# A change to a kernel

A Trainium2 kernel in raw Bass. Each change is traced through the code before it is run; then its result is given, and at the end why.

## The inputs

From the reference program:

~~~python
D_MODEL = 1024
BATCH = 1
SEQ = 1024
DEPTH = 1
CHUNK = 64
D_POOL = D_MODEL // 2
POOL_WINDOWS = (2, 4, 8, 16)
POOL_GROUPS = len(POOL_WINDOWS)
POOL_GC = D_POOL // POOL_GROUPS
D_MLSTM = D_MODEL // 2
N_HEADS = 4
HEAD_DIM = D_MLSTM // N_HEADS
CONV_K = 4
N_GROUPS = 4
EXPERTS_PER_GROUP = 8
N_EXPERTS = N_GROUPS * EXPERTS_PER_GROUP
TOP_K = 2
D_EXPERT = D_MODEL // 2
MOE_BLOCK = 128
EPS = 1e-6
SPLIT_SIZES = (D_POOL, D_MLSTM, D_MLSTM, D_MLSTM, D_MLSTM, N_HEADS, N_HEADS, D_MODEL, D_MODEL)
N_IN = sum(SPLIT_SIZES)
DEPTH_2 = 2
D_INNER = 2 * D_MODEL
N_BRANCH = 4
BRANCH_W = D_INNER // N_BRANCH
HGRN_HEADS = 4
RET_HEADS = 4
RET_DECAY_EXP0 = 5.0
ROPE_BASE = 10000.0
SSM_HEAD_DIM = 64
SSM_HEADS = BRANCH_W // SSM_HEAD_DIM
SSM_GROUPS = 2
SSM_STATE = 128
SSM_CONV = 4
SSM_CONV_CH = BRANCH_W + 2 * SSM_GROUPS * SSM_STATE
SSM_DT_MIN = 0.001
SSM_DT_MAX = 0.1
GLA_HEADS = 4
GLA_KEY_W = BRANCH_W // 2
GLA_LOWRANK = 16
GLA_GATE_TEMP = 16.0
def setup_inputs(seed=0):
    out = dict(first_inputs(seed))
    for name, value in second_inputs(seed + 1).items():
        if name != "x":
            out[name + "_2"] = value
    return out
def setup_inputs(seed=0):
    import zlib
    import numpy as np
    out = dict(_drawn_inputs(seed))
    spreads = {}
    factors = {'b_rg': 8.0, 'ssm_a_log_2': 3.661, 'ssm_d_2': 8.0, 'ssm_norm_g_2': 2.908}
    for name, (base, spread) in spreads.items():
        noise = np.random.default_rng([zlib.crc32(name.encode()), seed]).standard_normal(out[name].shape)
        drawn = base * np.exp(spread * noise) if base else spread * noise
        out[name] = jnp.asarray(drawn.astype(out[name].dtype))
    for name, factor in factors.items():
        out[name] = (out[name] * factor).astype(out[name].dtype)
    return out
~~~

## The kernel

This version passes the check below. Parts that the changes do not touch are left out, as marked.

~~~python
from contextlib import ExitStack
import numpy as np
import concourse.bass as bass
from concourse import mybir
F32 = mybir.dt.float32
F32R = mybir.dt.float32r
I32 = mybir.dt.int32
U32 = mybir.dt.uint32
ALU = mybir.AluOpType
ACT = mybir.ActivationFunctionType
AX = mybir.AxisListType.X
EPS = 1e-6
# ... lines 13 to 18 left out
C_PCNT, C_PM, C_EPS, C_LNS, C_END = 952, 1016, 1018, 1019, 1020
P1 = {"g_mix": 0, "g_ffn": 8, "g_final": 16, "g_head": 24, "pscale": 28, "convq": 32, "convk": 48, "b_i": 64, "b_f": 65}
# ... lines 21 to 24 left out
SHARED = {
    "gate_rows": "rows fabs flog fcum ig_rel wi_log em_log kw_log sp_log m_scan fmix lb_dif vec",
# ... lines 27 to 32 left out
    "routing": "first_scale route router diag_g row_scale logits gates dest block_e n_blocks tab_ix tab_gate hot",
# ... lines 34 to 55 left out
class Marks:
    def __init__(self):
        self.sem, self.n, self.place, self.dry = {}, {}, {}, True
    def up(self, signal, *key, by=1):
        name = HOME.get(signal, signal)
        n = self.n[name] = self.n.get(name, 0) + by
        assert not self.dry or (signal,) + key not in self.place
        self.place[(signal,) + key] = n
        return self.sem.get(name), by
    def at(self, signal, *key):
        if self.dry:
            return None, 1
        return self.sem[HOME.get(signal, signal)], self.place[(signal,) + key]
# ... lines 69 to 97 left out
def mm3(t, o, l, r, st, sp):
    t.matmul(o, l[0], r[0], start=st, stop=False)
    t.matmul(o, l[0], r[1], start=False, stop=False)
    return t.matmul(o, l[1], r[0], start=False, stop=sp)
def step_all(*gens):
    for g in gens:
# ... lines 104 to 111 stand in the diff
            alive = next(prep, 0) is None
            done_p += 1
    while alive:
        alive = next(prep, 0) is None
def build(nc, d, out):
    ctx = ExitStack()
    with ctx:
# ... lines 119 to 134 left out
        CT = sb("CT", [128, C_END])
        RM = sb("RM", [128, 1024])
        LM = sb("LM", [128, 7 * 64], I32)
        PV = sb("PV", [128, P1N + 2 * P2N])
        SM = sb("SM", [128, 256])
# ... lines 140 to 151 left out
        up, at = marks.up, marks.at
# ... lines 153 to 171 left out
        ident = CT[:, C_ID:C_ID + 128]
        ones = CT[:, C_ONE:C_ONE + 128]
        posm = CT[:, C_POSM:C_POSM + 128]
        negm = CT[:, C_NEGM:C_NEGM + 128]
        strict = CT[:, C_STR:C_STR + 128]
        iota = CT[:, C_IOTA:C_IOTA + 128]
        eps = CT[:, C_EPS:C_EPS + 1]
        ident8 = CT[0:8, C_ID:C_ID + 8]
        cact = MD[:, 64:72]
        def pick(h, n, m=128):
            return CT[0:n, C_ID + h:C_ID + h + 1].broadcast_to([n, m])
        def p1(nm, i=0):
            c = P1[nm] + i
            return PV[:, c:c + 1]
        def p2(layer, nm, i=0, n=1):
            c = P1N + layer * P2N + P2[nm] + i
            return PV[:, c:c + n]
# ... lines 189 to 201 left out
        def scalar_squares(a, U):
# ... lines 203 to 205 left out
            for k in range(2):
                free(a, wa, "sq", tag, k)
                for i in range(2):
                    a.wait_ge(*at("yz", U, k, i))
                    a.activation(half(tl("sq", tag, k), i), half(tl("y", U, k), i), ACT.Square).then_inc(*up("squared", tag, k, i))
# ... lines 211 to 256 left out
        def scalar_square(a, tag, k, i):
            if k % 2 == 0:
                free(a, wa, "sq", tag, i, k // 2)
            a.activation(square_of(tag, k, i), X[:, k, token_half(i)], ACT.Square).then_inc(*up("squared", tag, k, i))
# ... lines 261 to 290 left out
        GAIN = SM[:, 32:40]
        INPUT_GAIN = SM[:, 40:48]
        EPS2 = SM[:, 48:49]
        def vector_gains(v):
            g = PV[:, P1["g_final"]:P1["g_final"] + 8]
# ... lines 296 to 301 left out
        def scalar_chunk_square(a, c):
            free(a, wa, "sq", "mid", c)
            a.wait_ge(*at("x_moe", c, 1))
            a.activation(c8(tl("sq", "mid", c)), X[:, :, c * 128:(c + 1) * 128], ACT.Square).then_inc(*up("squared", "mid", c))
# ... lines 306 to 364 left out
        def moe_plan():
# ... lines 366 to 380 left out
            wa.give(("R",), ("gates",), ("stg", 7, 1))
# ... lines 382 to 460 left out
            for room, base in ((loose, 10), (rounds, 0)):
                for n, ends in room.free:
                    if n >= base:
                        for i in range(2):
                            wa.free.append((pair_tile[room is rounds, n] + i, ends))
# ... lines 466 to 575 left out
        def views():
# ... lines 577 to 589 left out
            RT.update(GT=r3[:, 0:16].rearrange("p (k c) -> p k c", k=2), ex=r3[:, 16:24], den=r3[:, 24:32],
                      cnt=r3[:, 32:64].bitcast(I32), pad=r3[:, 64:96], pend=r3[:, 96:128], poff=r3[:, 128:160],
                      sh=r3[:, 160:176].bitcast(I32), jb=r3[:, 176:192], pb=r3[:, 192:208], far=r3[:, 208:240],
                      BI=SM[:, 144:160].bitcast(I32), DS=SM[:, 192:208], DI=SM[:, 208:224].bitcast(I32),
                      NBK=SM[:, 225:226].bitcast(I32), TI=tab[:, 0:48].bitcast(I32), tab=tab)
            return RT
        def moe_sync(s):
            def load_piece(key, src):
                free(s, loose, *key)
                s.dma_start(raw_piece(*key), src).then_inc(*up(piece_sem(*key), *key, by=16))
# ... lines 600 to 636 left out
        def vector_router(v):
            w = tl("wrt")[:, 0:288].rearrange("p (k n) -> p k n", n=36)
            g = PV[:, P1["g_ffn"]:P1["g_ffn"] + 8]
# ... lines 640 to 642 left out
        def vector_diagonal(v, n):
            g = PV[:, P1["g_ffn"] + 4 * n:P1["g_ffn"] + 4 * n + 4]
# ... lines 645 to 692 left out
        def moe_scalar(a):
            V = views()
            def row(c):
# ... lines 696 to 706 left out
                a.dma_start(h2d[c * 128:(c + 1) * 128, :], tl("stg", c)).then_inc(*up(f"h2_out{c // 2}", c, by=16))
# ... lines 708 to 727 left out
            def close(j):
# ... lines 729 to 736 left out
                a.dma_start(ybd[j * 128:(j + 1) * 128, :], yb).then_inc(*up(f"yb_out{j % 2}", j, by=16))
# ... lines 738 to 782 left out
        def moe_tensor(t):
# ... lines 784 to 819 left out
            def hidden(j, between=None):
# ... lines 821 to 823 left out
                for k in range(8):
# ... lines 825 to 833 left out
                    if k == 3:
                        o.then_inc(*up("gu_half", j))
                        if between is not None:
# ... lines 837 to 888 left out
        def moe_gpsimd(g):
# ... lines 890 to 893 left out
            def block(j):
# ... lines 895 to 897 left out
                g.indirect_dma_start(out=tl("xr", j), out_offset=None, in_=h2d, in_offset=bass.IndirectOffsetOnAxis(
                    ap=V["TI"][:, j:j + 1].bitcast(U32), axis=0)).then_inc(*up(gsem(j), "xr", j, by=16))
# ... lines 900 to 919 left out
        def moe_vector(v):
# ... lines 921 to 985 left out
            v.tensor_tensor(GT[:, 1, :], GT[:, 0, :], ex, ALU.mult).then_inc(*up("gates"))
# ... lines 987 to 1032 left out
            v.wait_ge(*at("gates"))
# ... lines 1034 to 1068 left out
                v.tensor_tensor(hid, hid, ps("up", j), ALU.mult).then_inc(*up("hid", j))
# ... lines 1070 to 1117 left out
        KIND = "ssgghhhhrrrr"
# ... lines 1119 to 1198 left out
        def plan_split(layer, n):
            m, _, c0, last = TILE[layer][n]
            for part in range(1 if c0 is not None else 2):
# ... lines 1202 to 1206 left out
        def scalar_split(a, layer, n):
            m, _, c0, _ = TILE[layer][n]
            a.wait_ge(*at(raw_sem(layer, m), layer, m))
            for part in range(1 if c0 is not None else 2):
                free(a, wss, "ws", layer, n, part)
            a.activation(parts(layer, n)[0], raw_of(layer, n), ACT.Copy).then_inc(*up("w_hi", layer, n))
        def vector_split(v, layer, n):
            hi, lo = parts(layer, n)
            v.wait_ge(*at("w_hi", layer, n))
            v.tensor_tensor(lo, raw_of(layer, n), hi.bitcast(F32), ALU.subtract).then_inc(*up("w_lo", layer, n))
        def sync_raw(s, layer, m):
            src = SRC[layer][m][0]
            free(s, raws, "raw", layer, m)
            s.dma_start(raw(layer, m)[:, 0:src.shape[1]], src).then_inc(*up(raw_sem(layer, m), layer, m, by=16))
# ... lines 1221 to 1268 left out
        def vector_next(v, U, nm):
            layer, n = number(U, nm)
            if n < LAST[layer]:
                vector_split(v, layer, n + 1)
# ... lines 1273 to 1329 left out
        def sync_emit(s, U, n, ready):
            i = BRANCH[U % 12] + n
            if i not in (6, 7):
                s.wait_ge(*at(*ready))
                s.dma_start(yd[U // 12, i * 128:(i + 1) * 128, :], tl("y", U, n)).then_inc(*up(f"y{i}", U // 12, "store", by=16))
# ... lines 1335 to 1356 left out
        def tensor_states(t, U):
            t.wait_ge(*at("copied", "v", owner(U), 3))
            for i in range(2):
                free(t, banks, "kv", U, i)
                t.wait_ge(*at("turned", U, i))
                for c in range(4 * i, min(4 * i + 4, 7)):
                    for n in range(count(U)):
                        rows = head_rows(U, n)
                        o = t.matmul(ps("kv", U, i)[rows, (c % 4) * 128:(c % 4) * 128 + 128], c8(tl("KE", U))[:, c, rows], val(U, n, c),
# ... lines 1366 to 1386 left out
        def tensor_outputs(t, U, n, qd, masked):
            P, s, rows = tl("P", U, n), tl("s", U), head_rows(U, n)
# ... lines 1389 to 1394 left out
            for i in range(2):
                t.wait_ge(*at("state", U, 3 + 3 * i))
                for j in range(4):
                    c = 4 * i + j
                    if c:
                        o = t.matmul(ps("o", U, n, i)[:, j * 128:(j + 1) * 128], c8(s)[rows, c, :], c8(qd)[rows, c, :], start=False,
                                     stop=j == 3)
                o.then_inc(*up("o_mm", U, n, i))
        def scalar_outputs(a, U, n):
            free(a, wa, "osq", U, n)
            for i in range(2):
                a.wait_ge(*at("o_mm", U, n, i))
                a.activation(half(tl("osq", U, n), i), ps("o", U, n, i), ACT.Square).then_inc(*up("osq", U, n, i))
# ... lines 1408 to 1548 left out
        def tensor_decay(t, U):
# ... lines 1550 to 1555 left out
            for c in range(8):
                for n in N:
                    rows = head_rows(U, n)
                    for b in range(0, 128, 32):
                        o = t.matmul(ps("base", U, n)[b:b + 32, c * 32:(c + 1) * 32], c8(k)[rows, c, b:b + 32], c8(q)[rows, c, b:b + 32],
# ... lines 1561 to 1563 left out
            def products(l):
# ... lines 1565 to 1569 left out
                for c in range(8):
                    for n in N:
                        rows = head_rows(U, n)
                        chunk = c8(E)[rows, c, :]
                        keys = chunk if l else c8(k)[rows, c, :]
# ... lines 1575 to 1620 left out
        def vector_decay(v, U):
# ... lines 1622 to 1631 left out
            def products(l):
                B, h = 2 << l, 1 << l
                for n in N:
                    pv = tl("P", U, n).rearrange("p (c j b) -> p c j b", c=8, b=B)[:, :, :, h:B]
# ... lines 1636 to 1639 left out
                    v.copy_predicated(pv, mv, bv).then_inc(*up("placed", U, l, n))
# ... lines 1641 to 1685 left out
        def plan_prep_h(U):
# ... lines 1687 to 1693 left out
            next(q)
# ... lines 1695 to 1698 left out
            next(q)
# ... lines 1700 to 1712 left out
        def scalar_prep_h(a, U):
# ... lines 1714 to 1723 left out
            next(q)
# ... lines 1725 to 1731 left out
            next(q)
# ... lines 1733 to 1737 left out
            next(gate)
# ... lines 1739 to 1741 left out
            next(gate)
# ... lines 1743 to 1845 left out
        def sync_prep_r(s, U):
            if PLACE[U % 12] == 0:
                for n in range(4):
                    free(s, wa, "rc", U // 12, n)
                for n in range(4):
                    s.dma_start(tl("rc", U // 12, n), d["rot"][n]).then_inc(*up("rc_in", U // 12, n, by=16))
# ... lines 1852 to 1932 left out
        M = "m"
        NL = len(SRC[M])
        def tile_no(nm):
            return NO[M, nm]
# ... lines 1937 to 1967 left out
                wa.give(("h", M, j), ("h_lo", M, 2 * j + 1, 1))
            wa.give(("zero",), ("zeroed",))
        def start_slot(nm, k):
            return half(tl(nm, M, k // 2), k % 2)
        def mixer_start_sync(s):
            def x_half(i):
                for k in range(8):
                    s.dma_start(X[:, k, i * 512:(i + 1) * 512], d["xT"][k * 128:(k + 1) * 128, i * 512:(i + 1) * 512]).then_inc(
# ... lines 1976 to 1983 stand in the diff
            for dst, nm in ((RM, "rm"), (LM, "lm")):
                s.dma_start(dst[:, :], d[nm]).then_inc(*up("masks", nm, by=16))
            s.dma_start(MD[:, 64:72], d["cT"]).then_inc(*up("c_in", by=16))
        def mixer_start_tensor(t):
            for i in range(2):
# ... lines 1989 to 1999 left out
        first_scale = SM[:, 192:200]
        def mixer_start_scalar(a):
            def gained(k, i):
                a.wait_ge(*at(x_sem(k, i), "x_in", i))
                a.activation(HH[:, k, i * 512:(i + 1) * 512], X[:, k, i * 512:(i + 1) * 512], ACT.Identity,
                             scale=p1("g_mix", k)).then_inc(*up("xg_hi", k, i))
            def square(k, i):
                if i:
                    a.wait_ge(*at("sq_summed", M, k, 0))
                a.activation(start_slot("sq", k), X[:, k, i * 512:(i + 1) * 512], ACT.Square).then_inc(*up("squared", M, k, i))
# ... lines 2010 to 2012 left out
                a.activation(r, ps("rms", M, i), ACT.Ln, scale=1.0 / 1024, bias=eps).then_inc(*up("rms_ln", M, i))
                a.wait_ge(*at("rms_ln", M, i))
                a.activation(r, r, ACT.Exp, scale=-0.5).then_inc(*up("rms", M, i))
            def round_(k, i):
                hs = slice(i * 512, (i + 1) * 512)
# ... lines 2018 to 2024 stand in the diff
                square(k, 0)
            for k in range(8):
                gained(k, 1)
            scalar_split(a, M, 1)
            for k in range(8):
                square(k, 1)
            root(0)
            for k in range(8):
                round_(k, 0)
            root(1)
# ... lines 2035 to 2040 stand in the diff
                for j in range(3):
                    free(a, wa, "mv", 0, j)
            a.wait_ge(*at("first_scale", i))
            for q in range(4 * i, 4 * i + 4):
                c, z = q // 2, q % 2
                a.wait_ge(*at("pj_mm", M, 0, c))
# ... lines 2047 to 2049 left out
        def mixer_start_vector(v):
            def rest_gained(k, i):
                hs = slice(i * 512, (i + 1) * 512)
                v.wait_ge(*at("xg_hi", k, i))
                v.scalar_tensor_tensor(out=tl_rounded("xl", k)[:, hs], in0=X[:, k, hs], scalar=p1("g_mix", k),
                                       in1=HH[:, k, hs].bitcast(F32), op0=ALU.mult, op1=ALU.subtract).then_inc(*up("xg_lo", k, i))
            def scale(k, i):
# ... lines 2057 to 2059 left out
                v.scalar_tensor_tensor(out=start_slot("h", k), in0=X[:, k, hs], scalar=p1("g_mix", k), in1=tl("r", M)[:, hs],
# ... lines 2061 to 2067 left out
            vector_split(v, M, 0)
# ... lines 2069 to 2071 left out
            vector_ones(v, 0)
            vector_split(v, M, 1)
            for i in range(2):
                v.wait_ge(*at("rms", M, i))
                for k in range(8):
                    scale(k, i)
# ... lines 2078 to 2083 stand in the diff
        def vector_ones(v, p):
            for j in range(3):
                free(v, wa, "mv", p, j)
                g = 2 * len(bank_chunks(j))
                o = v.memset(tl("mv", p, j)[:, 0:g * 129].rearrange("p (g e) -> p g e", e=129)[:, :, 128:129], 1.0)
            o.then_inc(*up("mv_ones", p))
        def plan_mixer_values(p):
            n = tile_no(f"v{p}")
# ... lines 2092 to 2100 left out
        def tensor_mixer_values(t, p):
            n = tile_no(f"v{p}")
# ... lines 2103 to 2138 left out
        def scalar_mixer_values(a, p):
            n = tile_no(f"v{p}")
# ... lines 2141 to 2155 left out
        def vector_mixer_values(v, p):
            n = tile_no(f"v{p}")
            sums = SM[:, 184:190]
            yield
            if p:
                vector_ones(v, p)
                vector_split(v, M, n + 1)
# ... lines 2163 to 2176 left out
        def sync_mixer_values(s, p):
            sync_split(s, M, tile_no(f"v{p}") + 1)
            yield from idle(4)
        def plan_rows():
            for nm in ("ig", "fp"):
                wa.take(nm)
            yield from plan_pass(M, tile_no("rows"), lambda i: ("rows", i))
        def vector_rows(v):
            n = tile_no("rows")
# ... lines 2186 to 2193 stand in the diff
                v.tensor_scalar(half(tl("fp")[0:4, :], i), b[32:36, :], PV[32:36, P1["b_f"]:P1["b_f"] + 1], None, ALU.add).then_inc(
# ... lines 2195 to 2201 stand in the diff
            wa.give(("lse",), ("flog",))
            wa.take("bt")
            wa.give(("fp",), ("fcum",))
            for nm in ("mw", "em", "kw"):
                wa.take(nm)
            wa.give(("bt",), ("em_log",))
        def vector_row_sums(v):
# ... lines 2209 to 2218 left out
            mp = SM[0:4, 0:9]
# ... lines 2220 to 2232 left out
            sp = SM[0:4, 16:24]
# ... lines 2234 to 2243 left out
        def scalar_row_exps(a):
            W_, EM, KW, sp = tl("mw")[32:36, :], tl("em")[0:4, :], tl("kw")[0:4, :], SM[0:4, 16:24]
            a.wait_ge(*at("kw_log"))
            a.activation(KW, KW, ACT.Exp, bias=CT[0:4, C_LNS:C_LNS + 1]).then_inc(*up("kw_exp"))
# ... lines 2248 to 2253 left out
        def tensor_row_turn(t):
            b = ps("sm")
            free(t, banks, "sm")
            for n, (nm, ready) in enumerate((("ig", "ig_rel"), ("kw", "kw_exp"), ("em", "em_exp"))):
                t.wait_ge(*at(ready))
                for c in range(8):
                    t.transpose(b[:, n * 32 + c * 4:n * 32 + c * 4 + 4], tl(nm)[0:4, c * 128:(c + 1) * 128], CT[0:4, 0:4])
            t.wait_ge(*at("sp_exp"))
            for h in range(4):
                o = t.matmul(b[:, 96 + 8 * h:104 + 8 * h], pick(h, 4), SM[0:4, 16:24], start=True, stop=True)
            o.then_inc(*up("sm_mm"))
        HEAD = ("q", "k", "og")
        def plan_head(h):
            for c in range(2):
                wa.take("cu", h, c)
                wa.take("cy", h, c)
                steps = plan_pass(M, tile_no(f"{HEAD[c]}{h}"), lambda i: ("copied", "cu", h, c, i))
                next(steps)
# ... lines 2272 to 2274 left out
                next(steps)
                yield
                next(steps, None)
                wa.give(("cu", h, c), ("conv", h, c, 0))
            wa.take("og", h)
            yield from plan_pass(M, tile_no(f"og{h}"), lambda i: ("copied", "og", h, i))
        def tensor_head(t, h):
            for nm in HEAD:
                yield from tensor_pass(t, M, tile_no(f"{nm}{h}"))
        def scalar_head(a, h):
            for c in range(2):
                if h == 0 and c == 0:
                    scalar_row_size(a)
                steps = scalar_pass(a, M, tile_no(f"{HEAD[c]}{h}"), ("cu", h, c))
                if h == 0 and c == 1:
                    next(steps)
                    yield
                    scalar_row_exps(a)
                    next(steps)
                    yield
                else:
                    yield from steps
            steps = scalar_pass(a, M, tile_no(f"og{h}"), ("og", h), ACT.Sigmoid)
            next(steps)
            yield
            next(steps)
# ... lines 2301 to 2304 left out
        def vector_head(v, h):
            def conv(c):
# ... lines 2307 to 2309 left out
                v.tensor_scalar(y, u, p1(nm, 12 + h), None, ALU.mult).then_inc(*up("conv", h, c, 3))
                for j in (2, 1, 0):
                    v.wait_ge(*at("conv", h, c, j + 1))
                    v.scalar_tensor_tensor(out=y[:, 3 - j:1024], in0=u[:, 0:1021 + j], scalar=p1(nm, j * 4 + h),
                                           in1=y[:, 3 - j:1024], op0=ALU.mult, op1=ALU.add).then_inc(*up("conv", h, c, j))
            if h == 0:
                ev, fp4 = tl("lse")[0:4, :], tl("fp")[0:4, :]
                free(v, wa, "lse")
                v.wait_ge(*at("rows", 1))
                v.scalar_tensor_tensor(out=ev, in0=fp4, scalar=-1.0, in1=fp4, op0=ALU.mult, op1=ALU.max).then_inc(*up("fabs"))
            vector_split(v, M, tile_no(f"q{h}") + 1)
# ... lines 2321 to 2324 left out
            vector_split(v, M, tile_no(f"k{h}") + 1)
# ... lines 2326 to 2329 left out
            vector_split(v, M, tile_no(f"og{h}") + 1)
            yield
            yield
        def sync_head(s, h):
            for nm in HEAD:
                yield from sync_pass(s, M, tile_no(f"{nm}{h}"))
# ... lines 2336 to 2373 left out
        def tensor_core(t, h):
# ... lines 2375 to 2397 left out
            for i in range(2):
                free(t, banks, "wb", h, i)
                t.matmul(ps("wb", h, i), CT[32:36, C_ID + 32 + h:C_ID + 33 + h].broadcast_to([4, 128]), half(W_, i), start=True,
# ... lines 2401 to 2431 left out
        def scalar_core(a, h):
            E, sq = tl("E", M, h), tl("zsq", h)
            den, rr = SM[:, 160:168], SM[:, 176:184]
            if h == 0:
                a.wait_ge(*at("sm_mm"))
                a.activation(SM[:, 32:160], ps("sm")[:, 0:128], ACT.Copy).then_inc(*up("copied", "sm"))
            for i in range(2):
                a.wait_ge(*at("mdif", h, i))
                a.activation(half(E, i), half(E, i), ACT.Exp, scale=-1.0, bias=CT[:, C_LNS:C_LNS + 1]).then_inc(*up("eexp", h, i))
# ... lines 2441 to 2444 left out
            for b in range(3):
# ... lines 2446 to 2449 left out
                a.activation(c8(sq)[:, cs[0]:cs[-1] + 1, :], o[:, :, 0:128], ACT.Square,
# ... lines 2451 to 2455 left out
        def vector_core(v, h):
            aT, kwT, emT = (SM[:, o:o + 32].rearrange("p (c h) -> p c h", h=4) for o in (32, 64, 96))
            dec = SM[:, 128:160].rearrange("p (h c) -> p h c", c=8)
            den, s2, rr = SM[:, 160:168], SM[:, 168:176], SM[:, 176:184]
# ... lines 2460 to 2520 left out
            for i in range(2):
                v.wait_ge(*at("zT_mm", h, i))
                v.scalar_tensor_tensor(out=half(og, i), in0=ps("zT", h, i), scalar=p1("g_head", h), in1=half(og, i), op0=ALU.mult,
                                       op1=ALU.mult).then_inc(*up("hm", h, i))
            yield
        def plan_pool():
# ... lines 2527 to 2529 left out
                for i in range(2):
                    brief("yp", gi, i, end=("yp", gi, i))
                for n in range(1 + (gi > 0)):
                    wa.give(("win", gi, n), ("yp_mm", gi, 1))
            for gi in range(4):
# ... lines 2535 to 2550 stand in the diff
            pooled(3)
            wa.give(("wpool",), ("yp_mm", 3, 1))
            yield
            yield from gates
        def tensor_pool(t):
            def pooled(gi):
                t.wait_ge(*at("win_diff", gi))
                for i in range(2):
                    free(t, banks, "yp", gi, i)
                    t.matmul(ps("yp", gi, i), tl("wpool")[:, gi * 128:(gi + 1) * 128], half(tl("win", gi, gi and gi % 2), i),
                             start=True, stop=True).then_inc(*up("yp_mm", gi, i))
            t.wait_ge(*at("wpool"))
# ... lines 2563 to 2574 stand in the diff
            pooled(3)
            yield
            yield from gates
        def scalar_pool(a):
            for gi in range(4):
                yield from scalar_pass(a, M, tile_no(f"u{gi}"), ("u", gi))
            yield from scalar_gates(a, 0)
        def vector_pool(v):
            def pooled(gi):
                free(v, wa, "yp", gi)
                for i in range(2):
                    v.wait_ge(*at("yp_mm", gi, i))
                    v.tensor_scalar(half(tl("yp", gi), i), ps("yp", gi, i), p1("pscale", gi), None, ALU.mult).then_inc(
                        *up("yp", gi, i))
            def windows(gi):
# ... lines 2590 to 2605 left out
                v.tensor_tensor(cur[:, 0:wn], cur[:, 0:wn], CT[:, C_PCNT + gi * 16:C_PCNT + gi * 16 + wn], ALU.mult).then_inc(
# ... lines 2607 to 2611 left out
            for gi in range(4):
                vector_split(v, M, tile_no(f"u{gi}") + 1)
# ... lines 2614 to 2616 left out
                if gi:
                    pooled(gi - 1)
                yield
            gates = vector_gates(v, 0)
            next(gates)
            windows(3)
# ... lines 2623 to 2629 stand in the diff
            s.dma_start(tl("wpool")[:, 0:512], d["wpool"]).then_inc(*up("wpool", by=16))
            for gi in range(4):
                yield from sync_pass(s, M, tile_no(f"u{gi}"))
            yield from sync_gates(s, 0)
        def plan_gates(m):
            wa.take("mg", m)
            yield from plan_pass(M, tile_no(f"ga{m}"), lambda i: ("copied", "mg", m, i))
            wa.take("gb", m)
            yield from plan_pass(M, tile_no(f"gb{m}"), lambda i: ("copied", "gb", m, i))
        def tensor_gates(t, m):
            for nm in ("ga", "gb"):
                yield from tensor_pass(t, M, tile_no(f"{nm}{m}"))
        def scalar_gates(a, m):
            yield from scalar_pass(a, M, tile_no(f"ga{m}"), ("mg", m), ACT.Sigmoid)
            yield from scalar_pass(a, M, tile_no(f"gb{m}"), ("gb", m), ACT.Sigmoid)
        def vector_gates(v, m):
            vector_split(v, M, tile_no(f"ga{m}") + 1)
# ... lines 2647 to 2651 left out
            vector_split(v, M, tile_no(f"gb{m}") + 1)
            yield
            yield
        def sync_gates(s, m):
            for nm in ("ga", "gb"):
                yield from sync_pass(s, M, tile_no(f"{nm}{m}"))
# ... lines 2658 to 2682 left out
        def sync_branches(s, m):
            def quarter(x):
# ... lines 2685 to 2688 left out
                s.dma_start(tl("wq", x), d["wada"][n // 6, n % 6][:, q * 1024:(q + 1) * 1024]).then_inc(
                    *up(f"expert_weights{x % AHEAD}", "wq", x, by=16))
# ... lines 2691 to 2775 left out
        def mixer_plan():
# ... lines 2777 to 2786 left out
            for i in range(2):
# ... lines 2788 to 2790 left out
                for m in range(8):
                    n = tile_no(f"wo{m}{i}")
# ... lines 2793 to 2804 left out
        def mixer_sync(s):
            mixer_start_sync(s)
            step_all(sync_mixer_values(s, 0), sync_pass(s, M, tile_no("rows")))
# ... lines 2808 to 2812 left out
            s.wait_ge(*at("pj_mm", M, tile_no("gb7"), 1))
            for k in range(8):
                s.dma_start(X[:, k, :], d["xT"][k * 128:(k + 1) * 128, :]).then_inc(*up(x_sem(k), "x_again", by=16))
            free(s, wa, "wrt")
            s.dma_start(tl("wrt")[:, 0:324], d["wrt"]).then_inc(*up("wrt", by=16))
            for i in range(2):
                for m in range(8):
                    n = tile_no(f"wo{m}{i}")
                    if n < LAST[M]:
                        sync_split(s, M, n + 1)
        def mixer_tensor(t):
            mixer_start_tensor(t)
            step_all(tensor_mixer_values(t, 0))
            tensor_half(t, M, tile_no("rows"), 0, ready=lambda k, i: ("h_lo", M, k, i))
            tensor_first_scale(t, 1)
            tensor_half(t, M, tile_no("rows"), 1, ready=lambda k, i: ("h_lo", M, k, i))
# ... lines 2829 to 2833 left out
            for i in range(2):
                for m in range(8):
                    tensor_half(t, M, tile_no(f"wo{m}{i}"), i, lambda k, hs: (HH[:, k, hs], tl_rounded("mg", k)[:, hs]),
# ... lines 2837 to 2847 left out
        def mixer_scalar(a):
# ... lines 2849 to 2861 left out
            for i in range(2):
                for m in range(8):
                    n = tile_no(f"wo{m}{i}")
# ... lines 2865 to 2874 left out
            a.activation(SM[:, 226:227], eps, ACT.Ln)
            square(7, 1)
            scalar_root(a, "ffn", 1)
        def mixer_vector(v):
# ... lines 2879 to 2889 left out
            for i in range(2):
                for m in range(8):
                    n = tile_no(f"wo{m}{i}")
                    if n < LAST[M]:
                        vector_split(v, M, n + 1)
# ... lines 2895 to 2901 left out
                    if i and 2 < m < 7:
                        v.wait_ge(*at("rms", "ffn", 0))
                        for k in (2 * m - 6, 2 * m - 5):
                            vector_normed(v, H, "ffn", k, 0, p1("g_ffn", k))
# ... lines 2906 to 2914 left out
        def mixer_gpsimd(g):
# ... lines 2916 to 2918 left out
            g.dma_start(ybd[4096:6144, :].rearrange("(j p) n -> p j n", p=128),
                        tl("zero").unsqueeze(1).broadcast_to([128, NB - 32, 1024])).then_inc(*up("zeroed", by=16))
# ... lines 2921 to 2923 left out
        def first_tiles(U):
            return [number(U, nm) for nm in ("rows", "x0", "x1")]
# ... lines 2926 to 2976 left out
        def scalar_first(a, U):
            layer, tiles = U // 12, first_tiles(U)
            for i in range(2):
                for x, (_, n) in enumerate(tiles):
# ... lines 2981 to 2999 left out
                    if (i, x) == (1, 1):
# ... lines 3001 to 3003 left out
                        a.activation(SM[0:8, 224:225], p2(layer, "alog")[0:8, :], ACT.Exp).then_inc(*up("aneg", layer))
# ... lines 3005 to 3009 left out
        def vector_first(v, U):
# ... lines 3011 to 3013 left out
            for i in range(2):
                for x, (_, n) in enumerate(tiles):
                    if i == 0 and x < 2 and layer:
# ... lines 3017 to 3019 left out
                        vector_split(v, layer, tiles[x + 1][1])
# ... lines 3021 to 3025 left out
                    elif (i, x) == (1, 0):
                        vector_input(v, layer, 1)
                        vector_split(v, layer, tiles[2][1] + 1)
# ... lines 3029 to 3045 left out
        def sync_first(s, U):
            layer, tiles = U // 12, first_tiles(U)
            for i in range(2):
                for x in range(3):
# ... lines 3050 to 3053 left out
                    elif (i, x) == (1, 2) and layer == 0:
                        s.wait_ge(*at("rms", "mid"))
                        s.dma_start(rd, tl("r", "mid")).then_inc(*up("r_out", by=16))
# ... lines 3057 to 3099 left out
        def scalar_prep_s(a, U):
# ... lines 3101 to 3107 left out
            for n in range(2 if first else 0, 4):
                x = scalar_project(a, U, f"x{n}", ("u", U, n))
                next(x)
# ... lines 3111 to 3115 left out
                next(x)
# ... lines 3117 to 3123 left out
            for n in range(2):
                z = scalar_project(a, U, f"z{n}", ("zg", U, n), ACT.Silu)
                next(z)
# ... lines 3127 to 3129 left out
                next(z)
# ... lines 3131 to 3148 left out
        def vector_prep_s(v, U):
# ... lines 3150 to 3153 left out
            for n in range(2 if first else 0, 4):
# ... lines 3155 to 3158 left out
                if first and n == 2:
# ... lines 3160 to 3163 left out
                    v.tensor_scalar(E8, D8, SM[0:8, 224:225], -1.0, ALU.mult, ALU.mult).then_inc(*up("vec", "da", layer))
# ... lines 3165 to 3300 left out
        def vector_core_s(v, U):
# ... lines 3302 to 3312 left out
            for n in range(2):
# ... lines 3314 to 3329 left out
                for z in range(2):
                    h = 2 * j_ + z
                    P = tl("P", U, n, z)
# ... lines 3333 to 3375 left out
        def gpsimd_core_s(g, U):
            layer = U // 12
            if PLACE[U % 12] == 0:
                g.wait_ge(*at("cu", layer))
                g.dma_start(cd[layer, 0], tl("cu", layer)[0:8, :]).then_inc(*up("cu_out", layer, by=16))
                g.wait_ge(*at("ecu", layer))
                g.dma_start(cd[layer, 1], tl("sE", layer)[0:8, :]).then_inc(*up("ecu_out", layer, by=16))
            g.wait_ge(*at("cu_out", layer))
            for n in range(2):
                h = 4 * PLACE[U % 12] + 2 * n
                last = (U, 0) if n else (U - 1, 1) if PLACE[U % 12] else None
                for z in range(2):
# ... lines 3388 to 3390 left out
                    g.dma_start(tl("P", U, n, z), cd[layer, 0, h + z:h + z + 1, :].broadcast_to([128, 1024])).then_inc(
                        *up(f"decay_row{z}", U, n, by=16))
# ... lines 3393 to 3396 left out
                for z in range(2):
                    g.dma_start(tl("tmp", U, n)[z * 64:(z + 1) * 64, :],
                                cd[layer, 1, h + z:h + z + 1, :].broadcast_to([64, 1024])).then_inc(*up("decay_rows", U, n, z, by=16))
        def sync_core_s(s, U):
            yield from idle(16)
        def plan_prep_g(U):
# ... lines 3403 to 3409 left out
            next(values)
            yield
            wa.take("lse", U)
            for _ in range(3):
                next(values)
                yield
            next(values, None)
# ... lines 3417 to 3436 left out
        def scalar_prep_g(a, U):
            values = scalar_values(a, U)
            for c in range(4):
                next(values)
# ... lines 3441 to 3446 left out
            next(gate)
# ... lines 3448 to 3450 left out
            next(gate)
# ... lines 3452 to 3492 left out
        PREPS = {
# ... lines 3494 to 3511 left out
        def pieces_of(steps):
# ... lines 3513 to 3518 left out
            for _ in steps:
# ... lines 3520 to 3525 left out
        def plan_units(layer):
# ... lines 3527 to 3529 left out
            for U in range(U0, U0 + 12):
                core_sizes = pieces_of(CORES["plan"][KIND[U % 12]](U))
                core = CORES["plan"][KIND[U % 12]](U)
                prep_sizes, prep = [], None
                if U < U0 + 11:
                    prep_sizes = pieces_of(PREPS["plan"][KIND[U % 12 + 1]](U + 1))
                    prep = PREPS["plan"][KIND[U % 12 + 1]](U + 1)
# ... lines 3537 to 3539 left out
                for c, _ in enumerate(core):
# ... lines 3541 to 3548 left out
                    while done < len(prep_sizes) - 1 and done * len(core_sizes) < (c + 1) * len(prep_sizes):
# ... lines 3550 to 3552 left out
                        next(prep)
# ... lines 3554 to 3559 left out
                for _ in prep or ():
# ... lines 3561 to 3563 left out
        def units(name, e, layer, squares=lambda e, U: None, between=lambda e, U: None, norm=lambda e, U, n: None,
# ... lines 3565 to 3568 left out
            for U in range(U0, U0 + 12):
                core = CORES[name][KIND[U % 12]](e, U)
                prep = PREPS[name][KIND[U % 12 + 1]](e, U + 1) if U < U0 + 11 else iter(())
                for c, steps in enumerate(PACE[U]):
                    if c == 0 and U > U0:
                        squares(e, U - 1)
                    next(core)
# ... lines 3576 to 3585 left out
                    for _ in range(steps):
                        next(prep)
# ... lines 3588 to 3595 left out
                for _ in prep:
# ... lines 3597 to 3611 left out
        def sync_input(s, layer, i):
            for k in range(8):
                s.wait_ge(*at(*x_ready(layer, k, i)))
                s.dma_start(xd[k * 128:(k + 1) * 128, token_half(i)], X[:, k, token_half(i)]).then_inc(*up(f"x_out{i}", layer, k, by=16))
# ... lines 3616 to 3689 left out
        def output_sync(s, layer):
            def load_w(i, p):
                free(s, raws, "wo", layer, i, p)
                n = raws.has["wo", layer, i, p]
                s.dma_start(RAW[:, n, 0:2048], d["wo2"][layer, ORDER[2 * p] // 2]).then_inc(*up(f"raw{n}", "wo", layer, i, p, by=16))
            def load_y(q):
                i, j = load_key(q)
                free(s, wa, "yl", layer, i, j)
                for z in range(2):
# ... lines 3699 to 3702 left out
                    s.dma_start(half(tl("yl", layer, i, j), z), yd[layer, b * 128:(b + 1) * 128, token_half(i)]).then_inc(
                        *up(f"y{b}", layer, "load", i, by=16))
# ... lines 3705 to 3712 left out
            if layer == 0:
                free(s, wa, "rb")
                s.wait_ge(*at("r_out"))
                s.dma_start(tl("rb"), rd).then_inc(*up("r_back", by=16))
            for m in range(8):
                s.dma_start(X[:, m, :], xd[m * 128:(m + 1) * 128, :]).then_inc(*up("x_back", layer, m, by=16))
# ... lines 3719 to 3727 left out
        def result_sync(s, layer, i):
            if layer == 0:
                sync_input(s, 1, i)
            else:
                for k in range(8):
                    s.wait_ge(*at("normed", "fin", k, i))
                    s.dma_start(out[k * 128:(k + 1) * 128, token_half(i)], X[:, k, token_half(i)]).then_inc(*up("stored", k, i, by=16))
# ... lines 3735 to 3806 left out
        def output_vector(v, layer):
# ... lines 3808 to 3818 left out
            def middle(m):
# ... lines 3820 to 3822 left out
                for i in range(2):
                    xs = X[:, m, token_half(i)]
                    v.scalar_tensor_tensor(out=xs, in0=xs, scalar=p1("g_final", m), in1=half(tl("rb"), i), op0=ALU.mult,
# ... lines 3826 to 3837 left out
            if layer == 0:
                vector_split(v, 1, 0)
# ... lines 3840 to 3885 left out
        def bounds_vector(v, step):
            dl, e = SM[:, 240:244], [SM[:, 228 + 4 * n:232 + 4 * n] for n in range(2)]
# ... lines 3888 to 3898 left out
        def bounds_scalar(a):
            a.wait_ge(*at("lb_dif"))
            a.activation(LB[:, 8:12], SM[:, 240:244], ACT.Sigmoid, scale=-1.0).then_inc(*up("lb_sig"))
            for n in range(2):
                scalar_logsig(a, ("lb", n), SM[:, 228 + 4 * n:232 + 4 * n])
# ... lines 3904 to 3907 left out
        def sync_program(s):
            mixer_sync(s)
            s.dma_start(GK[:, :], d["gk"]).then_inc(*up("small_in", "gk", by=16))
# ... lines 3911 to 3914 left out
            s.wait_ge(*at("stored", 7, 1))
        def vector_program(v):
            v.wait_ge(*at("consts", "ct"))
            mixer_vector(v)
            moe_vector(v)
            for layer in range(2):
# ... lines 3921 to 3927 stand in the diff
                layer_scalar(a, layer)
            for k in range(8):
                a.wait_ge(*at("x_new", 1, k, 1))
                scalar_square(a, "fin", k, 1)
            scalar_root(a, "fin", 1)
        def gpsimd_program(g):
            g.wait_ge(*at("consts", "ct"))
# ... lines 3935 to 3945 left out
        def tensor_program(t):
            t.wait_ge(*at("consts", "ct"))
# ... lines 3948 to 3975 left out
def constants():
    p = np.arange(128)
    s, t = p[:, None], p[None, :]
    ct = np.zeros((128, C_END), np.float32)
    ct[:, C_ID:C_ID + 128] = s == t
    ct[:, C_ONE:C_ONE + 128] = 1.0
    ct[:, C_CAUS:C_CAUS + 128] = s <= t
    ct[:, C_POSM:C_POSM + 128] = np.where(s <= t, 0.0, BIG)
    ct[:, C_NEGM:C_NEGM + 128] = np.where(s <= t, 0.0, -BIG)
    ct[:, C_STR:C_STR + 128] = s < t
    ct[:, C_IOTA:C_IOTA + 128] = t
    ct[:, C_TOK:C_TOK + 8] = s + 128 * np.arange(8)[None, :]
    ct[:, C_BLK:C_BLK + NB] = 128 * np.arange(NB)[None, :]
    for g in range(4):
        ct[:, C_PCNT + 16 * g:C_PCNT + 16 * g + 16] = 1.0 / np.minimum(np.arange(16) + 1, 2 << g)
    ct[:, C_PM] = p < 64
    ct[:, C_EPS] = EPS
    ct[:, C_LNS] = np.log(INV_SQRT_128)
    ct[:, C_PM + 1] = p >= 64
# ... lines 3995 to 4012 left out
    return ct, rm, lm.reshape(128, 448), rot
def kernel(**inputs):
# ... lines 4015 to 4024 left out
    ct, rm, lm, rot = constants()
    a = {"ct": ct, "rm": rm, "lm": lm, "rot": rot}
# ... lines 4027 to 4044 left out
    pv = np.zeros((128, P1N + 2 * P2N), np.float32)
    def put(at, v):
        pv[:, at:at + v.shape[1]] = v
    put(P1["g_mix"], col(f["g_mix"][0]))
# ... lines 4049 to 4055 left out
    pv[0:4, P1["b_i"]] = f["b_if"][0][0:4]
    pv[32:36, P1["b_f"]] = f["b_if"][0][4:8]
    for l in range(n2):
# ... lines 4059 to 4064 left out
        pv[0:8, b + P2["dtb"]] = f["ssm_dt_bias_2"][l]
        pv[0:8, b + P2["alog"]] = f["ssm_a_log_2"][l]
# ... lines 4067 to 4070 left out
    a["pv"] = pv
# ... lines 4072 to 4105 left out
~~~

## The check

Each version is built for the chip and then run in the instruction-level simulator with its race detector on. The run must end, and the outputs must be finite and agree with the reference within bounds. A version can fail by a data race, a semaphore race, a deadlock, NaN or inf, wrong values, a read of memory that it has not written, or a refusal by the build. The simulator fills memory that was never written with NaN and refuses most reads of bytes that still belong to an earlier tile. The race detector takes semaphore waits and drains, with what follows from them, as order. Queue order serves between TensorE's matmuls and transposes, except in the row-tile case below; on another engine it does not order a compute instruction's write after an earlier compute instruction's read, whatever the distance. It also counts as data races, when nothing orders them, two engines on one PSUM bank and 32-partition quadrant, reads included; two matmuls from different row tiles of one tiling mode into one bank and quadrant; and two Pool instructions in which different Q7 cores both read or both write the same 16 partitions, the cores being counted from each operand's start partition. A wait on an engine's compute instruction covers its earlier compute instructions. Most reads of SBUF or PSUM bytes last written under another tensor's name are refused, padding included.

## Change 1, to the kernel above

~~~diff
--- before.py
+++ after.py
@@ -104,8 +104,9 @@
         for _ in g:
             pass
 def weave(core, prep, n_core, n_prep):
-    done_c = done_p = 0
-    alive = prep is not None
+    done_c = 0
+    alive = next(prep, 0) is None
+    done_p = 1
     for _ in core:
         done_c += 1
         while alive and done_p * n_core < done_c * n_prep:
@@ -1976,8 +1977,8 @@
                         *up(x_sem(k, i), "x_in", i, by=16))
             s.dma_start(PV[:, :], d["pv"]).then_inc(*up("consts", "pv", by=16))
             sync_raw(s, M, 0)
+            s.dma_start(CT[:, :], d["ct"]).then_inc(*up("consts", "ct", by=16))
             x_half(0)
-            s.dma_start(CT[:, :], d["ct"]).then_inc(*up("consts", "ct", by=16))
             x_half(1)
             sync_raw(s, M, 1)
             sync_split(s, M, 0)
@@ -2018,7 +2019,6 @@
                 a.wait_ge(*at("h_scaled", M, k, i))
                 a.wait_ge(*at("pj_mm", M, 0, 2 * i + 1))
                 a.activation(HH[:, k, hs], start_slot("h", k), ACT.Copy).then_inc(*up("h_hi", M, k, i))
-            a.wait_ge(*at("consts", "pv"))
             scalar_split(a, M, 0)
             for k in range(8):
                 gained(k, 0)
@@ -2035,6 +2035,7 @@
             scalar_first_values(a, 0)
             for k in range(8):
                 round_(k, 1)
+            scalar_split(a, M, 2)
             scalar_first_values(a, 1)
         def scalar_first_values(a, i):
             if i == 0:
@@ -2078,6 +2079,8 @@
                     if k:
                         rest(k - 1, i)
                 rest(7, i)
+                if i:
+                    vector_split(v, M, 2)
                 v.wait_ge(*at("first_scale_mm", i))
                 v.tensor_scalar(first_scale[:, 4 * i:4 * i + 4], ps("first_scale", i)[:, 0:4], 1.0, None, ALU.mult).then_inc(
                     *up("first_scale", i))
@@ -2186,8 +2189,6 @@
             for nm in ("ig", "fp"):
                 free(v, wa, nm)
             for i in range(2):
-                if i:
-                    vector_split(v, M, n + 1)
                 b = ps("pj", M, n, i)
                 v.wait_ge(*at("pj_mm", M, n, i))
                 v.tensor_scalar(half(tl("ig")[0:4, :], i), b[0:4, :], PV[0:4, P1["b_i"]:P1["b_i"] + 1], None, ALU.add)
@@ -2195,7 +2196,6 @@
                     *up("rows", i))
                 yield
         def scalar_rows(a):
-            scalar_split(a, M, tile_no("rows") + 1)
             yield from idle(2)
         def plan_row_sums():
             wa.take("lse")
@@ -2535,16 +2535,18 @@
                 wa.take("u", gi)
                 steps = plan_pass(M, tile_no(f"u{gi}"), lambda i: ("copied", "u", gi, i))
                 next(steps)
+                yield
+                next(steps)
                 if gi:
                     pooled(gi - 1)
-                yield
-                next(steps)
                 for n in range(1 + (gi > 0)):
                     wa.take("win", gi, n)
                 yield
                 next(steps, None)
                 wa.give(("u", gi), ("win_diff", gi))
             gates = plan_gates(0)
+            next(gates)
+            yield
             next(gates)
             yield
             next(gates)
@@ -2563,12 +2565,14 @@
             for gi in range(4):
                 steps = tensor_pass(t, M, tile_no(f"u{gi}"))
                 next(steps)
+                yield
+                next(steps)
                 if gi:
                     pooled(gi - 1)
                 yield
-                next(steps)
-                yield
             gates = tensor_gates(t, 0)
+            next(gates)
+            yield
             next(gates)
             yield
             next(gates)
@@ -2623,7 +2627,9 @@
             yield
             next(gates)
             yield
+            next(gates)
             pooled(3)
+            yield
             yield from gates
         def sync_pool(s):
             free(s, wa, "wpool")
@@ -3921,7 +3927,8 @@
                 layer_vector(v, layer)
             result_vector(v, 1, 1)
         def scalar_program(a):
-            a.wait_ge(*at("consts", "ct"))
+            a.wait_ge(*at("consts", "pv"))
+            a.activation(SM[:, 226:227], p1("g_mix"), ACT.Square)
             mixer_scalar(a)
             moe_scalar(a)
             for layer in range(2):
~~~

### Trace

1. Hunks, in order.
 - `weave`: `next(prep, 0)` runs once before the core loop, and `done_p` starts at 1. It touches the order of pieces on each engine.
 - `mixer_start_sync`: the `CT` load moves ahead of `x_half(0)`. It touches the SP queue and the signal `consts`.
 - `mixer_start_scalar`: the wait on `("consts", "pv")` goes.
 - `scalar_split(a, M, 2)` is placed before `scalar_first_values(a, 1)`.
 - `vector_split(v, M, 2)` is placed before the second `first_scale` copy.
 - `vector_rows` and `scalar_rows` lose the split of tile `rows + 1`.
 - `plan_pool`, `tensor_pool`, `vector_pool`: `pooled` moves later, with one more `next(gates)` before `pooled(3)`.
 - `scalar_program`: the wait on `ct` becomes a wait on `pv`, and a Square into `SM[:, 226:227]` is added.

2. `weave`. A generator that yields gives None, so `alive` is True; an exhausted one gives 0, so `alive` is False. With n_core = 4 and n_prep = 6, one prep piece is done first. After core piece 1, 1·4 < 6 gives a second and 2·4 < 6 is false. After piece 2, 8 < 12 gives a third. After piece 4, 20 < 24 gives the sixth. The total is unchanged, and only the first piece moves ahead of the core. A `prep` of None would now raise a TypeError. The call sites are left out, so this stays unproved, as does whether the earlier takes fit in the pools.

3. `CT` load order. The old issue order was `PV`, raw 0, x half 0, `CT`, x half 1. The new one is `PV`, raw 0, `CT`, x half 0, x half 1. Nothing else writes `CT` in the printed lines, so its bytes are safe. What matters is the semaphore, since both loads use one signal: `up("consts", "pv", by=16)` and `up("consts", "ct", by=16)`.

 `Marks.up` takes `name = HOME.get(signal, signal)`, which looks at the signal only and not at the key. Both loads therefore count on one semaphore. `place["consts", "pv"]` is some base b + 16 and `place["consts", "ct"]` is b + 32. If `consts` has no other user ahead of them, the values are 16 and 32.

4. Who waits on which value? Vector, GpSimd and Tensor each start with `wait_ge(*at("consts", "ct"))`, value 32. No printed increment of this signal follows, so 32 needs all of both loads, and that wait is sound.

 In the old Scalar program the first wait was also 32. The later wait for `pv`, value 16, stood behind it on the same queue, so both loads had landed and the value could not be ambiguous.

5. The new Scalar program begins `a.wait_ge(*at("consts", "pv"))`, value 16, with no wait on 32 before it. Can increments of the `CT` load help to meet it? Between the two issues SP runs `sync_raw(s, M, 0)`: `free(s, raws, "raw", M, 0)` and one load. That is the first use of a raw slot, so no printed line makes SP wait for `PV` to land.

 Both loads are therefore in flight on one semaphore. The Trainium skill's DMA page says that each participating engine posts its own +1 and that such a wait can pass before the earlier DMA has fully landed, because a later DMA's engine completions fill the count. For example, 10 engines of `PV` and 6 of `CT` make 16 while 6 shares of `PV` are missing. The `CT` load is issued even closer behind `PV` than before.

6. Does some other line order the two? For the increments of these two loads the SP queue gives issue order only; the same page denies completion order per issuing engine. No increment of `CT` is gated on a Scalar action, so the wait for 16 can be met by increments of either load. The fault is a semaphore race at Scalar's first instruction.

 What reads behind it is `a.activation(SM[:, 226:227], p1("g_mix"), ACT.Square)`, which reads `PV[:, 0:1]`. Partitions of `PV` may not have landed. The same missing order gives an unordered read of `PV`, and possibly an unwritten one, but that follows from the wait.

7. The new Square. Its input and output are SBUF, fp32, [128, 1], which is legal on ScalarE. Column 226 lies beside `NBK` at 225 and below 228, with no printed overlap. It is written again by `a.activation(SM[:, 226:227], eps, ACT.Ln)`. In between, Scalar waits on its own `rms_ln`, which covers its earlier instructions. The write after write closes there.

8. Scalar reads of `CT` without the wait for 32. The first printed one is `bias=eps` in `root(0)`, which reads `ps("rms", M, 0)`. The wait for that matmul would be in lines 2010 to 2012, left out. Tensor waits for `ct` before any matmul, so a wait on Tensor carries the order across. `gained`, `square` and `scalar_split` read `X`, `PV` and raw tiles only. No separate fault is shown here.

9. Tile 2's split. Does `rows + 1` equal 2? `pj_mm, M, 0` belongs to `v0`, and `vector_split` of 0 and 1 comes at the start, so `rows` is most likely 1. Scalar's split stands after `round_(7, 1)`, which waits `pj_mm, M, 0, 3` and Vector's `h_scaled`. Vector's split waits `w_hi` of 2 and stands after `rest(7, 1)`, which needs only those rounds. `scalar_first_values(a, 1)` then waits for `first_scale` 1, which Vector reaches after its split. No cycle appears if tile 2's slot comes from tile 0, though lines 1202 to 1206 are left out. Tile 2 is split exactly once on each engine, so `up`'s assertion of unique keys holds.

10. The pool. Tensor at gi = 1 runs half 0, yield, half 1, `pooled(0)`, yield. The plan runs `next`, yield, `next`, `pooled(0)`, then the `win` takes, in the same bank order. In the gates phase Tensor does three `next` calls with yields between them, `pooled(3)`, a yield, then the remainder: four yields, as before. Vector also gives four. The plan now takes `gb` before `pooled(3)` gives `win` and `wpool`, and whether the pool then has room cannot be formed from the printed lines.

11. Weighing. The ambiguous wait is Scalar's first instruction, and it holds in the order structure on every schedule. A detector of semaphore races should report it before any later data effect. Next come a data race on `PV` from the same cause, then a shortage of slots at build from the earlier takes. The forecast is a semaphore race on `consts`, at the wait for `pv`.

Verdict before the run: it fails with a semaphore race (chance of passing: 7 in 100).

### Result

The version failed with a semaphore race.

~~~text
SemaphoreRace: Activation (I-7927) waits for semaphore $100 consts >= 16, which can be met by SP (I-52) (incremented it to 16) and also by SP (I-54) (incremented it to 32): on hardware the wait may pass after either.
~~~

## Trying a fix

Steps 5 and 6 found this fault: `consts >= 16` is Scalar's wait for `pv`, I-52 is likely the `PV` load, reaching 16, and I-54 the `CT` load, reaching 32. SP must wait for `PV` before issuing `CT`; Scalar then keeps its earlier start.

~~~diff
--- before.py
+++ after.py
@@ -1978,4 +1978,5 @@
             s.dma_start(PV[:, :], d["pv"]).then_inc(*up("consts", "pv", by=16))
             sync_raw(s, M, 0)
+            s.wait_ge(*at("consts", "pv"))
             s.dma_start(CT[:, :], d["ct"]).then_inc(*up("consts", "ct", by=16))
             x_half(0)
~~~

Every increment of the `CT` load now follows SP's wait for the 16 increments of `PV`, so neither wait for 16 is ambiguous, and 32 still covers both loads. The `PV` load is already issued and needs no other engine, so no cycle arises. Counts and space stay the same. The remaining risk is a fault hidden by the first, in the moved pool steps, the early split of tile 2, or a left-out Scalar read of `CT`. Chance of passing: 85 in 100.

The patched version passed the check.

The run confirms that the race is gone and that no second fault shows; the patched version was not run on a chip. The patch cures the fault with more order than needed: `CT` and every later SP load are now issued only after `PV` lands, so that overlap is given up. Making Scalar wait for `at("consts", "ct")` would also mend it, at the price of the earlier start. Reading I-52 as the `PV` load was marked likely; the pass bears it out, since the one added line orders `CT`'s increments after `PV`'s.

## Why change 1 failed

The rule that decides the case is on the Trainium skill's DMA page: with two DMAs in flight on one semaphore, completions of the later one can fill the count that a wait meant for the earlier one. Before the change Scalar first waited for the full total of both loads, and its later `pv` wait was already settled by that. In the patched version the increments of `CT` are ordered after those of `PV`, so they cannot help to meet either wait.

A chip would be exposed as well: the page records early completions of a later DMA filling the count and stale partitions being read. Here the Square, which reads `p1("g_mix")`, could use `PV` bytes not yet landed. How often that happens was not run.

The trace in hindsight. The forecast was right. Step 5 decided it, and step 3 supplied the shared semaphore.

Steps 2, 8, 9 and 10 rested partly on left-out lines: the `weave` call sites, the wait before `root`, the slot choice for tile 2, and pool room. The patched version keeps all those edits and passed, so in the check, build included, a `None` prep, a slot shortage and a cycle over tile 2 did not occur. No run tested any of those hunks alone.

The unordered `PV` read named in step 6 has the same root. The patched version lacks it, since Scalar's wait can now be met only when `PV` has landed.

To carry over. When a wait asks for an earlier load's value on a shared DMA semaphore, check by the semaphore's name, not the key, whether a later load can add to it first. The wait is sound if the later load's increments are ordered after that wait or after the increments it counts, or if the wait stands behind one that covers the total. Otherwise give the later load another semaphore, make one of those orders, or wait for the total.
